# A change to a kernel

A Trainium2 kernel in raw Bass. Each change is traced through the code before it is run; then its result is given, and at the end why.

## The inputs

From the reference program:

~~~python
D_MODEL = 1024
BATCH = 1
SEQ = 512
DEPTH = 2
MEM_LEN = 256
RMS_EPS = 1e-6
POOL_GROUPS = 4
POOL_GROUP_W = D_MODEL // 16
POOL_W = POOL_GROUPS * POOL_GROUP_W
POOL_WINDOWS = (2, 4, 8, 16)
MOBA_HEADS = 4
MOBA_HD = D_MODEL // 16
MOBA_W = MOBA_HEADS * MOBA_HD
MOBA_BLOCK = 256
MOBA_TOPK = 3
MOBA_Q_CHUNK = 16
ROPE_THETA = 500000.0
ROPE_DIMS = MOBA_HD // 4
DN_HEADS = 8
DN_HD = D_MODEL // 16
DN_W = DN_HEADS * DN_HD
DN_CONV = 4
DN_CHUNK = 64
N_BRANCH = 3
OFF_POOL = 0
OFF_MOBA = OFF_POOL + POOL_W
OFF_DN_QKV = OFF_MOBA + 3 * MOBA_W
OFF_DN_BETA = OFF_DN_QKV + 3 * DN_W
OFF_DN_ALPHA = OFF_DN_BETA + DN_HEADS
OFF_DN_Z = OFF_DN_ALPHA + DN_HEADS
OFF_GATE = OFF_DN_Z + DN_W
IN_COLS = OFF_GATE + N_BRANCH * D_MODEL
XA_HEADS = 4
XA_HD = D_MODEL // 8
XA_W = XA_HEADS * XA_HD
DENSE_FF = 2816
N_EXPERTS = 8
MOE_TOPK = 2
EXPERT_FF = DENSE_FF // 2
N_DENSE = (DEPTH + 1) // 2
N_MOE = DEPTH // 2
kernel_name = "hybrid_pool_moba_gdn_moe_block"
~~~

The reference program's inputs, by name, type and shape:

~~~text
x: float32 [1, 512, 1024]
mem: float32 [1, 256, 1024]
positions: int32 [1, 512]
mix_norm_g: float32 [2, 1024]
w_in: float32 [2, 1024, 6160]
pool_w: float32 [2, 4, 64, 64]
pool_scale: float32 [2, 256]
dn_conv_w: float32 [2, 4, 1536]
dn_a_log: float32 [2, 8]
dn_dt_bias: float32 [2, 8]
dn_norm_g: float32 [2, 64]
w_up_pool: float32 [2, 256, 1024]
w_up_moba: float32 [2, 256, 1024]
w_up_dn: float32 [2, 512, 1024]
w_out: float32 [2, 1024, 1024]
xa_norm_g: float32 [2, 1024]
mem_norm_g: float32 [2, 1024]
xa_wq: float32 [2, 1024, 512]
xa_wkv: float32 [2, 1024, 1024]
xa_wo: float32 [2, 512, 1024]
ffn_norm_g: float32 [2, 1024]
dense_w_gate_up: float32 [1, 1024, 5632]
dense_w_down: float32 [1, 2816, 1024]
moe_router: float32 [1, 1024, 8]
moe_w_gate_up: float32 [1, 8, 1024, 2816]
moe_w_down: float32 [1, 8, 1408, 1024]
final_norm_g: float32 [1024]
~~~

## The kernel

This version passes the check below. Parts that the changes do not touch are left out, as marked.

~~~python
from contextlib import ExitStack
import numpy as np
import concourse.bass as bass
from concourse import mybir
F32 = mybir.dt.float32
F32R = mybir.dt.float32r
I32 = mybir.dt.int32
ALU = mybir.AluOpType
ACT = mybir.ActivationFunctionType
AX = mybir.AxisListType
P = 128
SEQ = 512
D = 1024
DEPTH = 2
MEM = 256
KT = D // P
TT = SEQ // P
RMS_EPS = 1e-6
POOL_WINDOWS = (2, 4, 8, 16)
HD = 64
PAIRS = 4
CH = 64
NC = SEQ // CH
MOBA_PAIRS = 2
XH = 4
FF = 1408
FT = FF // P
NE = 8
DENSE_PARTS = 2
UNIT = KT * P
BIG = FT * P
MIX_UNITS = 2 + 2 + MOBA_PAIRS * 2 + PAIRS * 4 + KT * 4 + KT + 4 + XH * 2 + KT // 2
LEVELS = 6
ROPE_HALF = 8
ROPE_THETA = 500000.0
NEG = -1e30
MAGIC = 12582912.0
V_MIXG, V_XAG, V_MEMG, V_FFNG, V_FING = 0, 8, 16, 24, 32
V_CONV = 40
V_POOLS = 88
V_DNG = 90
V_ALOG = 91
V_DTB = 95
V_DENSE = 99
NV = 100
C_ID, C_ONE, C_BONE, C_ROT, C_UB, C_VB = 0, 128, 256, 384, 512, 640
C_V64, C_U64, C_LOW, C_UPI, C_ID64, C_LV1 = 768, 832, 896, 960, 1024, 1088
C_LVT = 1152
C_CAUS = C_LVT + LEVELS * 64
C_CNT = C_CAUS + SEQ
C_FREQ = C_CNT + 2 * SEQ
C_RANK = C_FREQ + 1
C_EPS = C_RANK + NE
NCST = C_EPS + 1
def constants():
    c = np.zeros((P, NCST), np.float32)
    p = np.arange(P)[:, None]
    j = np.arange(P)[None, :]
    same = (p // HD) == (j // HD)
    c[:, C_ID:C_ID + P] = p == j
    c[:, C_ONE:C_ONE + P] = 1
    c[:, C_BONE:C_BONE + P] = same
    jd = j % HD
    c[:, C_ROT:C_ROT + P] = (1.0 * ((p == j - ROPE_HALF) & (jd >= ROPE_HALF) & (jd < 2 * ROPE_HALF))
                             - 1.0 * ((p == j + ROPE_HALF) & (jd < ROPE_HALF)))
    c[:, C_UB:C_UB + P] = same & (p <= j)
    c[:, C_VB:C_VB + P] = same & (p > j)
    r = p % CH
    k = np.arange(CH)[None, :]
    c[:, C_V64:C_V64 + CH] = r > k
    c[:, C_U64:C_U64 + CH] = r <= k
    c[:, C_LOW:C_LOW + CH] = r > k
    c[:, C_UPI:C_UPI + CH] = k >= r
    c[:, C_ID64:C_ID64 + CH] = r == k
    for l in range(LEVELS):
        s = 1 << l
        low = (r // (2 * s) == k // (2 * s)) & (r % (2 * s) >= s) & (k % (2 * s) < s)
        up = (r // (2 * s) == k // (2 * s)) & (k % (2 * s) >= s) & (r % (2 * s) < s)
        if l == 0:
            c[:, C_LV1:C_LV1 + CH] = low
        c[:, C_LVT + l * CH:C_LVT + (l + 1) * CH] = up
    t = np.arange(SEQ)[None, :]
    c[:, C_CAUS:C_CAUS + SEQ] = np.where(t - (SEQ - P) <= p, 0.0, NEG)
    for b in range(2):
        w = np.where(p < HD, POOL_WINDOWS[2 * b], POOL_WINDOWS[2 * b + 1])
        c[:, C_CNT + b * SEQ:C_CNT + (b + 1) * SEQ] = 1.0 / np.minimum(t + 1, w)
    freq = np.power(np.float32(ROPE_THETA), -np.arange(ROPE_HALF, dtype=np.float32) * np.float32(2.0) / np.float32(16))
    d = np.arange(P) % HD
    c[:, C_FREQ] = np.where(d < 2 * ROPE_HALF, freq[d % ROPE_HALF], 0.0)
    c[:, C_RANK:C_RANK + NE] = NE - np.arange(NE)[None, :]
    c[:, C_EPS] = RMS_EPS
    return c
def program(nc, x_t, mem_t, pos, cst, vec, wsm, wst, wdn, out_t):
    ctx = ExitStack()
    with ctx:
        def sb(name, shape, dt=F32):
            return ctx.enter_context(nc.sbuf_tensor(name, shape, dt))
        def sem(name):
            return ctx.enter_context(nc.semaphore(name))
        X = sb("X", [P, KT, SEQ])
        h_hi = sb("h_hi", [P, KT, SEQ], F32R)
        h_lo = sb("h_lo", [P, KT, SEQ], F32R)
        C = sb("C", [P, NCST])
        vecs = sb("vecs", [P, NV])
        NSM = 2 * P + KT * 16 + KT * NE
        wsmall = sb("wsmall", [P, NSM])
        raw = sb("raw", [P, 2, BIG])
        w_hi = sb("w_hi", [P, 2, BIG], F32R)
        w_lo = sb("w_lo", [P, 2, BIG], F32R)
        ropeC = sb("ropeC", [P, SEQ])
        ropeS = sb("ropeS", [P, SEQ])
        rinv = sb("rinv", [P, SEQ])
        tA = sb("tA", [P, SEQ])
        tB = sb("tB", [P, SEQ])
        tC = sb("tC", [P, SEQ])
        tD = sb("tD", [P, SEQ])
        tE = sb("tE", [P, SEQ])
        B_hi = sb("B_hi", [P, FT, SEQ], F32R)
        B_lo = sb("B_lo", [P, FT, SEQ], F32R)
        AR_COLS = 11500
        with ExitStack() as same:
            def first(name, shape, dt):
                return same.enter_context(nc.sbuf_tensor(name, shape, dt))
            M_hi = first("M_hi", [P, KT, SEQ], F32R)
            M_lo = first("M_lo", [P, KT, SEQ], F32R)
        with ExitStack() as same:
            N_hi = first("N_hi", [P, KT, MEM], F32R)
            N_lo = first("N_lo", [P, KT, MEM], F32R)
        AR = sb("AR", [P, AR_COLS])
        at = [0]
        def arena(*shape):
            n = int(np.prod(shape))
            a = AR[:, at[0]:at[0] + n]
            at[0] += n
            assert at[0] <= AR_COLS, at[0]
            if len(shape) == 2:
                return a.rearrange("p (a b) -> p a b", a=shape[0])
            if len(shape) == 3:
                return a.rearrange("p (a b c) -> p a b c", a=shape[0], b=shape[1])
            return a
        ps = ctx.enter_context(nc.psum_tensor("ps", [P, 8, SEQ], F32))
        ident = C[:, C_ID:C_ID + P]
        id64 = C[:, C_ID64:C_ID64 + CH]
        at[0] = 0
# ... lines 145 to 152 left out
        at[0] = 0
        px = [arena(16 + SEQ) for _ in range(2)]
        pw = [arena(16 + SEQ) for _ in range(2)]
        at[0] = 0
# ... lines 157 to 165 left out
        end_cv, at[0] = at[0], at_cv
        XX, MT, P1 = (arena(NC, CH) for _ in range(3))
        at[0] = end_cv
# ... lines 169 to 172 left out
        St = arena(CH)
        vn = arena(CH)
        ost = arena(NC)
        at[0] = 0
        cg = arena(NE, SEQ)
        lg, oh1, oh2, tt1, comb = (arena(TT, NE) for _ in range(5))
        m1, m2, m3 = (arena(TT) for _ in range(3))
        cb = arena(TT, P)
        gu = arena(SEQ)
        at[0] = 2 * KT * MEM
        xv = arena(2, XH * P)
        xvh = arena(2, P)
# ... lines 185 to 190 left out
        at[0] = 0
# ... lines 192 to 199 left out
        raw_full = [sem(f"raw_full{s}") for s in range(2)]
        raw_free = [sem(f"raw_free{s}") for s in range(2)]
        hi_full = [sem(f"hi_full{s}") for s in range(2)]
        split_full = [sem(f"split_full{s}") for s in range(2)]
        split_free = [sem(f"split_free{s}") for s in range(2)]
        pool_own = sem("pool_own")
        act_own = sem("act_own")
        dve_own = sem("dve_own")
        acc_free = [sem(f"acc_free{s}") for s in range(2)]
        to_act = sem("to_act")
        to_dve = sem("to_dve")
        act_pe = sem("act_pe")
        dve_pe = sem("dve_pe")
        act_dve = sem("act_dve")
        dve_act = sem("dve_act")
        dve_sp = sem("dve_sp")
        store_out = sem("store_out")
        block = ctx.enter_context(nc.Block())
        @block.sync
        def _(sp):
            sp.dma_start(C[:, :], cst).then_inc(load_cst, 16)
            sp.dma_start(tA[:, :].bitcast(I32), pos.to_broadcast([P, SEQ])).then_inc(load_pos, 16)
            sp.dma_start(X[:, :, :], x_t).then_inc(load_x, 16)
            for s in range(2):
                sp.sem_inc(raw_free[s], 1)
            with sp.Fori(0, DEPTH) as lay:
                sp.wait_ge(dve_sp, 1).then_inc(dve_sp, -1)
                sp.dma_start(vecs[:, :], vec[bass.ds(lay, 1)].rearrange("a p n -> (a p) n")).then_inc(load_vec, 16)
                sp.dma_start(wsmall[:, :], wsm[bass.ds(lay, 1)].rearrange("a p n -> (a p) n")).then_inc(load_sm, 16)
                with sp.Fori(0, MIX_UNITS // 2) as i:
                    for s in range(2):
                        sp.wait_ge(raw_free[s], 1).then_inc(raw_free[s], -1)
                        sp.dma_start(raw[:, s, 0:UNIT],
                                     wst[bass.ds(lay * (MIX_UNITS + DENSE_PARTS * 2 * FT) + i * 2 + s, 1)]
                                     .rearrange("a p n -> (a p) n")).then_inc(raw_full[s], 16)
                with sp.Fori(0, lay * (NE - DENSE_PARTS) + DENSE_PARTS) as e:
                    with sp.Fori(0, FT) as i:
                        for s in range(2):
                            sp.wait_ge(raw_free[s], 1).then_inc(raw_free[s], -1)
                            sp.dma_start(raw[:, s, 0:UNIT],
                                         wst[bass.ds(lay * (MIX_UNITS + DENSE_PARTS * 2 * FT) + MIX_UNITS
                                                     + e * (2 * FT) + i * 2 + s, 1)]
                                         .rearrange("a p n -> (a p) n")).then_inc(raw_full[s], 16)
                    with sp.Fori(0, KT // 2) as i:
                        for s in range(2):
                            sp.wait_ge(raw_free[s], 1).then_inc(raw_free[s], -1)
                            sp.dma_start(raw[:, s, :],
                                         wdn[bass.ds(lay * (DENSE_PARTS * KT) + e * KT + i * 2 + s, 1)]
                                         .rearrange("a p n -> (a p) n")).then_inc(raw_full[s], 16)
            for s in range(2):
                sp.wait_ge(raw_free[s], 1).then_inc(raw_free[s], -1)
                sp.dma_start(raw[:, s, 0:UNIT], wst[0:1].rearrange("a p n -> (a p) n")).then_inc(raw_full[s], 16)
            sp.wait_ge(dve_sp, 1).then_inc(dve_sp, -1)
            sp.wait_ge(dve_sp, 1).then_inc(dve_sp, -1)
            sp.dma_start(out_t, final).then_inc(store_out, 16)
            sp.wait_ge(store_out, 16)
        @block.gpsimd
        def _(pool):
            def rest(s, n):
                pool.wait_ge(hi_full[s], 1).then_inc(hi_full[s], -1)
                nc.gpsimd.tensor_tensor(w_lo[:, s, 0:n], raw[:, s, 0:n], w_hi[:, s, 0:n].bitcast(F32),
                                        ALU.subtract).then_inc(pool_own, 1)
                pool.wait_ge(pool_own, 1).then_inc(pool_own, -1)
                pool.sem_inc(raw_free[s], 1)
                pool.sem_inc(split_full[s], 1)
            with pool.Fori(0, DEPTH) as lay:
                with pool.Fori(0, MIX_UNITS // 2):
                    for s in range(2):
                        rest(s, UNIT)
                with pool.Fori(0, lay * (NE - DENSE_PARTS) + DENSE_PARTS):
                    with pool.Fori(0, FT):
                        for s in range(2):
                            rest(s, UNIT)
                    with pool.Fori(0, KT // 2):
                        for s in range(2):
                            rest(s, BIG)
        @block.tensor
        def _(pe):
            mm = nc.tensor.matmul
            def prod3(acc, whi, wlo, xhi, xlo, start, stop):
                mm(acc, wlo, xhi, start=start, stop=False)
                mm(acc, whi, xlo, start=False, stop=False)
                return mm(acc, whi, xhi, start=False, stop=stop)
            def unit(s, hi, lo, n=SEQ, nk=KT):
                pe.wait_ge(split_full[s], 1).then_inc(split_full[s], -1)
                pe.wait_ge(acc_free[s], 1).then_inc(acc_free[s], -1)
                for k in range(nk):
                    last = prod3(ps[:, s, 0:n], w_hi[:, s, k * P:(k + 1) * P], w_lo[:, s, k * P:(k + 1) * P],
                                 hi[:, k, 0:n], lo[:, k, 0:n], k == 0, k == nk - 1)
                return last
            def sumsq(n=SEQ):
                for k in range(KT):
                    pe.wait_ge(act_pe, 1).then_inc(act_pe, -1)
                    mm(ps[:, 2, 0:n], C[:, C_ONE:C_ONE + P], (tA, tE)[k % 2][:, 0:n],
                       start=(k == 0), stop=(k == KT - 1)).then_inc(to_act, 1)
            def both(o, a, b, n):
                for h in range(2):
# ... lines 297 to 304 left out
            with pe.Fori(0, DEPTH) as lay:
# ... lines 306 to 366 left out
                with pe.Fori(0, PAIRS):
# ... lines 368 to 377 left out
                    Q, K, V = (qkv[:, i, :] for i in range(3))
# ... lines 379 to 469 left out
                        last.then_inc(to_dve, 1)
                sumsq()
                pe.wait_ge(dve_pe, 1).then_inc(dve_pe, -1)
                for t in range(TT):
                    for k in range(KT):
                        c = 2 * P + KT * 16 + k * NE
                        for part in (h_lo, h_hi):
                            last = mm(ps[:, 4 + t, 0:NE], part[:, k, t * P:(t + 1) * P].bitcast(F32), wsmall[:, c:c + NE],
                                      start=(k == 0 and part is h_lo), stop=(k == KT - 1 and part is h_hi))
                last.then_inc(to_dve, 1)
                with pe.Fori(0, NE):
                    pe.wait_ge(dve_pe, 1).then_inc(dve_pe, -1)
                    for t in range(TT):
                        last = mm(ps[:, 3, t * P:(t + 1) * P], cb[:, t, :], ident, start=True, stop=True)
                    last.then_inc(to_dve, 1)
                pe.wait_ge(dve_pe, 1).then_inc(dve_pe, -1)
                with pe.Fori(0, lay * (NE - DENSE_PARTS) + DENSE_PARTS):
                    with pe.Fori(0, FT):
                        unit(0, h_hi, h_lo).then_inc(to_act, 1)
                        unit(1, h_hi, h_lo).then_inc(to_dve, 1)
                    pe.wait_ge(dve_pe, 1).then_inc(dve_pe, -1)
                    with pe.Fori(0, KT // 2):
                        for s in range(2):
                            unit(s, B_hi, B_lo, nk=FT).then_inc(to_dve, 1)
            sumsq()
        @block.scalar
        def _(act):
            def fn(out, in_, f, *posts, **kw):
                nc.scalar.activation(out, in_, f, **kw).then_inc(act_own, 1)
                act.wait_ge(act_own, 1).then_inc(act_own, -1)
                for p in posts:
                    act.sem_inc(p, 1)
            def rsqrt(out, in_, scale, *posts):
                fn(out, in_, ACT.Ln, scale=scale, bias=C[0:out.shape[0], C_EPS:C_EPS + 1])
                fn(out, out, ACT.Exp, *posts, scale=-0.5)
            def norm(src, n=SEQ):
                for k in range(KT):
                    if k >= 2:
                        act.wait_ge(to_act, 1).then_inc(to_act, -1)
                    fn((tA, tE)[k % 2][:, 0:n], src[:, k, 0:n], ACT.Square, act_pe)
                for _ in range(2):
                    act.wait_ge(to_act, 1).then_inc(to_act, -1)
                rsqrt(rinv[:, 0:n], ps[:, 2, 0:n], 1.0 / D, act_dve)
            def high(s, n=UNIT):
                act.wait_ge(raw_full[s], 16).then_inc(raw_full[s], -16)
                act.wait_ge(split_free[s], 1).then_inc(split_free[s], -1)
                nc.scalar.activation(w_hi[:, s, 0:n], raw[:, s, 0:n], ACT.Copy).then_inc(hi_full[s], 1)
# ... lines 517 to 525 left out
            with act.Fori(0, DEPTH) as lay:
# ... lines 527 to 557 left out
                with act.Fori(0, PAIRS):
# ... lines 559 to 574 left out
                    for l in range(1, LEVELS):
                        act.wait_ge(to_act, 1).then_inc(to_act, -1)
                        fn(P1.rearrange("p a b -> p (a b)"), ps[:, 2, :], ACT.Copy, act_pe)
                    act.wait_ge(to_act, 1).then_inc(to_act, -1)
                    fn(Uu.rearrange("p a b -> p (a b)"), ps[:, 2, :], ACT.Copy)
                    fn(wT.rearrange("p a b -> p (a b)"), ps[:, 3, :], ACT.Copy, act_pe)
                    act.wait_ge(dve_act, 1).then_inc(dve_act, -1)
                    rsqrt(ost, ost, 1.0 / HD, act_dve)
                with act.Fori(0, KT):
                    act.wait_ge(dve_act, 1).then_inc(dve_act, -1)
                    for b, s in enumerate((0, 1, 0)):
                        act.wait_ge(to_act, 1).then_inc(to_act, -1)
                        act.sem_inc(split_free[s], 1)
                        fn(gts[b][:, :], ps[:, s, :], ACT.Sigmoid, acc_free[s], act_dve)
# ... lines 589 to 618 left out
                norm(X)
                act.wait_ge(dve_act, 1).then_inc(dve_act, -1)
                fn(m3, m3, ACT.Exp, act_dve)
                with act.Fori(0, lay * (NE - DENSE_PARTS) + DENSE_PARTS):
                    def hidden(n):
                        act.wait_ge(to_act, 1).then_inc(to_act, -1)
                        act.sem_inc(split_free[0], 1)
                        act.wait_ge(dve_act, 1).then_inc(dve_act, -1)
                        fn(gu, ps[:, 0, :], ACT.Silu, acc_free[0], act_dve)
                        for s in range(2):
                            high(s, n)
                    with act.Fori(0, FT - 1):
                        hidden(UNIT)
                    hidden(BIG)
                    with act.Fori(0, KT // 2 - 1):
                        for s in range(2):
                            high(s, BIG)
                    for s in range(2):
                        high(s, UNIT)
                act.wait_ge(dve_act, 1).then_inc(dve_act, -1)
            act.wait_ge(dve_act, 1).then_inc(dve_act, -1)
            norm(X)
        @block.vector
        def _(dve):
            V = nc.vector
            def v(ins, *posts):
                ins.then_inc(dve_own, 1)
                dve.wait_ge(dve_own, 1).then_inc(dve_own, -1)
                for p in posts:
                    dve.sem_inc(p, 1)
            def parts(src, hi, lo, *posts):
                v(V.tensor_copy(hi, src))
                v(V.tensor_tensor(lo, src, hi.bitcast(F32), ALU.subtract), *posts)
            def tile_of(t, i):
                return t[:, bass.ds(i, 1), :].rearrange("p a n -> p (a n)")
            def norm(src, g, hi, lo, n=SEQ):
                dve.wait_ge(act_dve, 1).then_inc(act_dve, -1)
                for k in range(KT):
                    tmp = (tB, tC)[k % 2][:, 0:n]
                    v(V.scalar_tensor_tensor(out=tmp, in0=src[:, k, 0:n], scalar=vecs[:, g + k:g + k + 1],
                                             in1=rinv[:, 0:n], op0=ALU.mult, op1=ALU.mult))
                    parts(tmp, hi[:, k, 0:n], lo[:, k, 0:n])
                dve.sem_inc(dve_pe, 1)
# ... lines 662 to 685 left out
            with dve.Fori(0, DEPTH) as lay:
# ... lines 687 to 859 left out
                            x = tile_of(X, i * 4 + 2 * s + jj)
                            v(V.tensor_tensor(x, x, ps[:, (s, 2 + s)[jj], :], ALU.add), *((acc_free[s],) if jj else ()))
                dve.sem_inc(dve_act, 1)
                norm(X, V_FFNG, h_hi, h_lo)
                dve.wait_ge(to_dve, 1).then_inc(to_dve, -1)
                v(V.tensor_copy(lg, ps[:, 4:8, 0:NE]))
                rank = C[:, None, C_RANK:C_RANK + NE].to_broadcast([P, TT, NE])
                def spread(m):
                    return m[:, :, None].to_broadcast([P, TT, NE])
# ... lines 869 to 877 left out
                v(V.tensor_tensor(m3, m2, m1, ALU.subtract), dve_act)
                dve.wait_ge(act_dve, 1).then_inc(act_dve, -1)
                v(V.tensor_scalar(m1, m3, 1.0, None, ALU.add))
                v(V.reciprocal(m1, m1))
                v(V.tensor_tensor(m2, m3, m1, ALU.mult))
                v(V.tensor_tensor(oh1, oh1, spread(m1), ALU.mult))
                v(V.tensor_tensor(oh2, oh2, spread(m2), ALU.mult))
                v(V.tensor_tensor(comb, oh1, oh2, ALU.add))
                v(V.tensor_scalar(comb.rearrange("p a b -> p (a b)"), comb.rearrange("p a b -> p (a b)"),
                                  vecs[:, V_DENSE:V_DENSE + 1], None, ALU.max))
                with dve.Fori(0, NE) as e:
                    v(V.tensor_copy(cb, comb[:, :, bass.ds(e, 1)].to_broadcast([P, TT, P])), dve_pe)
                    dve.wait_ge(to_dve, 1).then_inc(to_dve, -1)
                    v(V.tensor_copy(tile_of(cg, e), ps[:, 3, :]))
                dve.sem_inc(dve_pe, 1)
                dve.sem_inc(dve_act, 1)
                with dve.Fori(0, lay * (NE - DENSE_PARTS) + DENSE_PARTS) as e:
                    with dve.Fori(0, FT) as i:
                        dve.wait_ge(act_dve, 1).then_inc(act_dve, -1)
                        dve.wait_ge(to_dve, 1).then_inc(to_dve, -1)
                        dve.sem_inc(split_free[1], 1)
                        v(V.tensor_tensor(tB[:, :], gu, ps[:, 1, :], ALU.mult), acc_free[1], dve_act)
                        v(V.tensor_tensor(tB[:, :], tB[:, :], tile_of(cg, e), ALU.mult))
                        parts(tB[:, :], tile_of(B_hi, i), tile_of(B_lo, i))
                    dve.sem_inc(dve_pe, 1)
                    with dve.Fori(0, KT // 2) as i:
                        for s in range(2):
                            dve.wait_ge(to_dve, 1).then_inc(to_dve, -1)
                            dve.sem_inc(split_free[s], 1)
                            x = tile_of(X, i * 2 + s)
                            v(V.tensor_tensor(x, x, ps[:, s, :], ALU.add), acc_free[s])
                dve.sem_inc(dve_act, 1)
                dve.sem_inc(dve_sp, 1)
            dve.wait_ge(act_dve, 1).then_inc(act_dve, -1)
            for k in range(KT):
                v(V.scalar_tensor_tensor(out=final[:, k, :], in0=X[:, k, :],
# ... lines 914 to 951 left out
def kernel(**inputs):
# ... lines 953 to 955 left out
    stream, down = [], []
    vec = np.zeros((DEPTH, P, NV), np.float32)
    small = np.zeros((DEPTH, P, 2 * P + KT * 16 + KT * NE), np.float32)
    for l in range(DEPTH):
# ... lines 960 to 971 left out
        vec[l, :, V_DNG] = np.concatenate([a["dn_norm_g"][l]] * 2)
        for c, name in ((V_ALOG, "dn_a_log"), (V_DTB, "dn_dt_bias")):
            vec[l, :, c:c + PAIRS] = np.repeat(a[name][l].reshape(PAIRS, 2).T, HD, axis=0)
        vec[l, :, V_DENSE] = 1 - l % 2
        for b in range(4):
            r = slice((b % 2) * HD, (b % 2 + 1) * HD)
            c = (b // 2) * P + (b % 2) * HD
# ... lines 979 to 982 left out
    arrays = {
# ... lines 984 to 986 left out
        "cst": constants(),
        "vec": vec,
        "wsm": small,
        "wst": np.concatenate(stream, axis=0),
        "wdn": np.concatenate(down, axis=0),
    }
    arrays = {k: np.ascontiguousarray(v) for k, v in arrays.items()}
    args = [nc.dram_tensor(k, v.shape, mybir.dt.from_np(v.dtype), kind="ExternalInput").ap() for k, v in arrays.items()]
    out = nc.dram_tensor("out_t", (P, KT, SEQ), F32, kind="ExternalOutput").ap()
# ... lines 996 to 1000 left out
~~~

## The check

Each version is built for the chip and then run in the instruction-level simulator with its race detector on. The run must end, and the outputs must be finite and agree with the reference within bounds. A version can fail by a data race, a semaphore race, a deadlock, NaN or inf, wrong values, a read of memory that it has not written, or a refusal by the build. The simulator fills memory that was never written with NaN and refuses most reads of bytes that still belong to an earlier tile.

## Change 1, to the kernel above

~~~diff
--- before.py
+++ after.py
@@ -27,6 +27,10 @@
 FT = FF // P
 NE = 8
 DENSE_PARTS = 2
+CAP = 256
+PASSES = SEQ // CAP
+NQ = NE * PASSES
+ST = CAP // P
 UNIT = KT * P
 BIG = FT * P
 MIX_UNITS = 2 + 2 + MOBA_PAIRS * 2 + PAIRS * 4 + KT * 4 + KT + 4 + XH * 2 + KT // 2
@@ -41,8 +45,10 @@
 V_DNG = 90
 V_ALOG = 91
 V_DTB = 95
-V_DENSE = 99
-NV = 100
+V_ROUTED = 99
+V_PART = 100
+V_NPART = V_PART + NE
+NV = V_NPART + 1
 C_ID, C_ONE, C_BONE, C_ROT, C_UB, C_VB = 0, 128, 256, 384, 512, 640
 C_V64, C_U64, C_LOW, C_UPI, C_ID64, C_LV1 = 768, 832, 896, 960, 1024, 1088
 C_LVT = 1152
@@ -51,7 +57,13 @@
 C_FREQ = C_CNT + 2 * SEQ
 C_RANK = C_FREQ + 1
 C_EPS = C_RANK + NE
-NCST = C_EPS + 1
+C_SU = C_EPS + 1
+C_SLOT = C_SU + P
+C_JPASS = C_SLOT + CAP
+C_JPART = C_JPASS + NQ
+C_JNUM = C_JPART + NQ
+C_JLT = C_JNUM + NQ + 1
+NCST = C_JLT + NQ * NQ
 def constants():
     c = np.zeros((P, NCST), np.float32)
     p = np.arange(P)[:, None]
@@ -89,6 +101,13 @@
     c[:, C_FREQ] = np.where(d < 2 * ROPE_HALF, freq[d % ROPE_HALF], 0.0)
     c[:, C_RANK:C_RANK + NE] = NE - np.arange(NE)[None, :]
     c[:, C_EPS] = RMS_EPS
+    c[:, C_SU:C_SU + P] = p < j
+    c[:, C_SLOT:C_SLOT + CAP] = np.arange(CAP)
+    q = np.arange(NQ)
+    c[:, C_JPASS:C_JPASS + NQ] = (q % PASSES) * CAP
+    c[:, C_JPART:C_JPART + NQ] = q // PASSES
+    c[:, C_JNUM:C_JNUM + NQ + 1] = np.arange(NQ + 1)
+    c[:, C_JLT:C_JLT + NQ * NQ] = (q[None, :] < q[:, None]).reshape(-1)
     return c
 def program(nc, x_t, mem_t, pos, cst, vec, wsm, wst, wdn, out_t):
     ctx = ExitStack()
@@ -110,6 +129,7 @@
         ropeC = sb("ropeC", [P, SEQ])
         ropeS = sb("ropeS", [P, SEQ])
         rinv = sb("rinv", [P, SEQ])
+        jobs = sb("jobs", [P, NQ + 2], I32)
         tA = sb("tA", [P, SEQ])
         tB = sb("tB", [P, SEQ])
         tC = sb("tC", [P, SEQ])
@@ -126,6 +146,11 @@
         with ExitStack() as same:
             N_hi = first("N_hi", [P, KT, MEM], F32R)
             N_lo = first("N_lo", [P, KT, MEM], F32R)
+        with ExitStack() as same:
+            Y_hi = first("Y_hi", [P, ST, D], F32R)
+            Y_lo = first("Y_lo", [P, ST, D], F32R)
+            Pm = first("Pm", [P, TT, CAP], F32R)
+            PT = first("PT", [P, ST, SEQ], F32R)
         AR = sb("AR", [P, AR_COLS])
         at = [0]
         def arena(*shape):
@@ -173,12 +198,23 @@
         St = arena(CH)
         vn = arena(CH)
         ost = arena(NC)
-        at[0] = 0
-        cg = arena(NE, SEQ)
-        lg, oh1, oh2, tt1, comb = (arena(TT, NE) for _ in range(5))
+        at[0] = 2 * ST * D + TT * CAP + ST * SEQ
+        hF = arena(KT, SEQ)
+        yF = hF[:, :, 0:CAP]
+        lg, oh1, oh2, tt1, comb, mask, rk = (arena(TT, NE) for _ in range(7))
         m1, m2, m3 = (arena(TT) for _ in range(3))
-        cb = arena(TT, P)
-        gu = arena(SEQ)
+        cnt = arena(NE)
+        flag = arena(NQ)
+        jpos = arena(NQ)
+        jw = arena(NQ, NQ)
+        jw2 = arena(NQ + 1, NQ)
+        jpart = arena(NQ + 1)
+        jbase = arena(NQ + 1)
+        jn = arena(1)
+        rj = arena(TT)
+        cj = arena(TT)
+        ws = arena(ST)
+        gu, hid = tB[:, 0:CAP], tC[:, 0:CAP]
         at[0] = 2 * KT * MEM
         xv = arena(2, XH * P)
         xvh = arena(2, P)
@@ -214,6 +250,11 @@
         dve_act = sem("dve_act")
         dve_sp = sem("dve_sp")
         store_out = sem("store_out")
+        dve_pool = sem("dve_pool")
+        pool_dve = sem("pool_dve")
+        H_hi = h_hi[:, :, :].rearrange("p (t a) s -> p t (a s)", a=2)
+        H_lo = h_lo[:, :, :].rearrange("p (t a) s -> p t (a s)", a=2)
+        hg, hh = B_lo, B_hi
         block = ctx.enter_context(nc.Block())
         @block.sync
         def _(sp):
@@ -222,33 +263,33 @@
             sp.dma_start(X[:, :, :], x_t).then_inc(load_x, 16)
             for s in range(2):
                 sp.sem_inc(raw_free[s], 1)
+            for s in range(2):
+                sp.wait_ge(raw_free[s], 1).then_inc(raw_free[s], -1)
+                sp.dma_start(raw[:, s, 0:UNIT], wst[s:s + 1].rearrange("a p n -> (a p) n")).then_inc(raw_full[s], 16)
             with sp.Fori(0, DEPTH) as lay:
                 sp.wait_ge(dve_sp, 1).then_inc(dve_sp, -1)
                 sp.dma_start(vecs[:, :], vec[bass.ds(lay, 1)].rearrange("a p n -> (a p) n")).then_inc(load_vec, 16)
                 sp.dma_start(wsmall[:, :], wsm[bass.ds(lay, 1)].rearrange("a p n -> (a p) n")).then_inc(load_sm, 16)
-                with sp.Fori(0, MIX_UNITS // 2) as i:
+                wbase = lay * (MIX_UNITS + DENSE_PARTS * 2 * FT)
+                dbase = lay * (DENSE_PARTS * KT)
+                def load_pair(src, at, n):
                     for s in range(2):
                         sp.wait_ge(raw_free[s], 1).then_inc(raw_free[s], -1)
-                        sp.dma_start(raw[:, s, 0:UNIT],
-                                     wst[bass.ds(lay * (MIX_UNITS + DENSE_PARTS * 2 * FT) + i * 2 + s, 1)]
-                                     .rearrange("a p n -> (a p) n")).then_inc(raw_full[s], 16)
-                with sp.Fori(0, lay * (NE - DENSE_PARTS) + DENSE_PARTS) as e:
-                    with sp.Fori(0, FT) as i:
-                        for s in range(2):
-                            sp.wait_ge(raw_free[s], 1).then_inc(raw_free[s], -1)
-                            sp.dma_start(raw[:, s, 0:UNIT],
-                                         wst[bass.ds(lay * (MIX_UNITS + DENSE_PARTS * 2 * FT) + MIX_UNITS
-                                                     + e * (2 * FT) + i * 2 + s, 1)]
-                                         .rearrange("a p n -> (a p) n")).then_inc(raw_full[s], 16)
+                        sp.dma_start(raw[:, s, 0:n], src[bass.ds(at + s, 1)].rearrange("a p n -> (a p) n")) \
+                            .then_inc(raw_full[s], 16)
+                with sp.Fori(0, MIX_UNITS // 2 - 1) as i:
+                    load_pair(wst, wbase + 2 + i * 2, UNIT)
+                load_pair(wst, wbase + MIX_UNITS, UNIT)
+                sp.wait_ge(dve_sp, 1).then_inc(dve_sp, -1)
+                n_jobs = sp.value_load(jobs[0:1, NQ + 1:NQ + 2], min_val=1, max_val=NQ)
+                with sp.Fori(0, n_jobs) as j:
+                    e = sp.value_load(jobs[0:1, bass.ds(j, 1)], min_val=0, max_val=NE - 1)
+                    with sp.Fori(0, FT - 1) as i:
+                        load_pair(wst, wbase + MIX_UNITS + e * (2 * FT) + 2 + i * 2, UNIT)
                     with sp.Fori(0, KT // 2) as i:
-                        for s in range(2):
-                            sp.wait_ge(raw_free[s], 1).then_inc(raw_free[s], -1)
-                            sp.dma_start(raw[:, s, :],
-                                         wdn[bass.ds(lay * (DENSE_PARTS * KT) + e * KT + i * 2 + s, 1)]
-                                         .rearrange("a p n -> (a p) n")).then_inc(raw_full[s], 16)
-            for s in range(2):
-                sp.wait_ge(raw_free[s], 1).then_inc(raw_free[s], -1)
-                sp.dma_start(raw[:, s, 0:UNIT], wst[0:1].rearrange("a p n -> (a p) n")).then_inc(raw_full[s], 16)
+                        load_pair(wdn, dbase + e * KT + i * 2, BIG)
+                    e1 = sp.value_load(jobs[0:1, bass.ds(j + 1, 1)], min_val=0, max_val=NE)
+                    load_pair(wst, wbase + MIX_UNITS + e1 * (2 * FT), UNIT)
             sp.wait_ge(dve_sp, 1).then_inc(dve_sp, -1)
             sp.wait_ge(dve_sp, 1).then_inc(dve_sp, -1)
             sp.dma_start(out_t, final).then_inc(store_out, 16)
@@ -262,17 +303,21 @@
                 pool.wait_ge(pool_own, 1).then_inc(pool_own, -1)
                 pool.sem_inc(raw_free[s], 1)
                 pool.sem_inc(split_full[s], 1)
-            with pool.Fori(0, DEPTH) as lay:
+            for s in range(2):
+                rest(s, UNIT)
+            with pool.Fori(0, DEPTH):
                 with pool.Fori(0, MIX_UNITS // 2):
                     for s in range(2):
                         rest(s, UNIT)
-                with pool.Fori(0, lay * (NE - DENSE_PARTS) + DENSE_PARTS):
-                    with pool.Fori(0, FT):
-                        for s in range(2):
-                            rest(s, UNIT)
-                    with pool.Fori(0, KT // 2):
-                        for s in range(2):
-                            rest(s, BIG)
+                pool.wait_ge(dve_pool, 1).then_inc(dve_pool, -1)
+                n_jobs = pool.value_load(jobs[0:1, NQ + 1:NQ + 2], min_val=1, max_val=NQ)
+                with pool.Fori(0, n_jobs):
+                    pool.sem_inc(pool_dve, 1)
+                    with pool.Fori(0, FT) as i:
+                        pool.wait_ge(dve_pool, 1).then_inc(dve_pool, -1)
+                        t = hh[:, bass.ds(i, 1), :].rearrange("p a n -> p (a n)")
+                        nc.gpsimd.tensor_tensor(t[:, CAP:2 * CAP], hid, t[:, 0:CAP].bitcast(F32),
+                                                ALU.subtract).then_inc(pool_dve, 1)
         @block.tensor
         def _(pe):
             mm = nc.tensor.matmul
@@ -286,6 +331,13 @@
                 for k in range(nk):
                     last = prod3(ps[:, s, 0:n], w_hi[:, s, k * P:(k + 1) * P], w_lo[:, s, k * P:(k + 1) * P],
                                  hi[:, k, 0:n], lo[:, k, 0:n], k == 0, k == nk - 1)
+                return last
+            def narrow(s, src, nk):
+                pe.wait_ge(split_full[s], 1).then_inc(split_full[s], -1)
+                pe.wait_ge(acc_free[s], 1).then_inc(acc_free[s], -1)
+                for k in range(nk):
+                    last = prod3(ps[:, s, 0:CAP], w_hi[:, s, k * P:(k + 1) * P], w_lo[:, s, k * P:(k + 1) * P],
+                                 src[:, k, 0:CAP], src[:, k, CAP:2 * CAP], k == 0, k == nk - 1)
                 return last
             def sumsq(n=SEQ):
                 for k in range(KT):
@@ -470,27 +522,87 @@
                         last.then_inc(to_dve, 1)
                 sumsq()
                 pe.wait_ge(dve_pe, 1).then_inc(dve_pe, -1)
+                for i in range(2 * TT):
+                    t, b = i // 2, 2 + i % 2
+                    if i >= 2:
+                        pe.wait_ge(dve_pe, 1).then_inc(dve_pe, -1)
+                    for a in range(4):
+                        last = nc.tensor.transpose(ps[:, b, a * P:(a + 1) * P],
+                                                   hF[:, (i % 2) * 4 + a, t * P:(t + 1) * P], ident)
+                    last.then_inc(to_dve, 1)
                 for t in range(TT):
                     for k in range(KT):
                         c = 2 * P + KT * 16 + k * NE
-                        for part in (h_lo, h_hi):
-                            last = mm(ps[:, 4 + t, 0:NE], part[:, k, t * P:(t + 1) * P].bitcast(F32), wsmall[:, c:c + NE],
-                                      start=(k == 0 and part is h_lo), stop=(k == KT - 1 and part is h_hi))
+                        last = mm(ps[:, 4 + t, 0:NE], hF[:, k, t * P:(t + 1) * P], wsmall[:, c:c + NE],
+                                  start=(k == 0), stop=(k == KT - 1))
                 last.then_inc(to_dve, 1)
-                with pe.Fori(0, NE):
-                    pe.wait_ge(dve_pe, 1).then_inc(dve_pe, -1)
-                    for t in range(TT):
-                        last = mm(ps[:, 3, t * P:(t + 1) * P], cb[:, t, :], ident, start=True, stop=True)
+                for _ in range(3):
+                    pe.wait_ge(dve_pe, 1).then_inc(dve_pe, -1)
+                for t in range(TT):
+                    for u in range(t + 1):
+                        mm(ps[:, 4, t * NE:(t + 1) * NE], C[:, C_SU:C_SU + P] if u == t else C[:, C_ONE:C_ONE + P],
+                           mask[:, u, :], start=(u == 0), stop=(u == t))
+                for u in range(TT):
+                    last = mm(ps[:, 4, TT * NE:(TT + 1) * NE], C[:, C_ONE:C_ONE + P], mask[:, u, :],
+                              start=(u == 0), stop=(u == TT - 1))
+                last.then_inc(to_dve, 1)
+                pe.wait_ge(dve_pe, 1).then_inc(dve_pe, -1)
+                n_jobs = pe.value_load(jobs[0:1, NQ + 1:NQ + 2], min_val=1, max_val=NQ)
+                with pe.Fori(0, n_jobs):
+                    pe.wait_ge(dve_pe, 1).then_inc(dve_pe, -1)
+                    for f in range(KT):
+                        b = 2 + f % 4
+                        if f >= 4:
+                            if f % 2:
+                                pe.wait_ge(dve_pe, 1).then_inc(dve_pe, -1)
+                            else:
+                                pe.wait_ge(act_pe, 1).then_inc(act_pe, -1)
+                        for h, part in enumerate((H_hi, H_lo)):
+                            for t in range(TT):
+                                last = mm(ps[:, b, h * CAP:(h + 1) * CAP], part[:, t, f * P:(f + 1) * P], Pm[:, t, :],
+                                          start=(t == 0), stop=(t == TT - 1))
+                        last.then_inc(to_dve if f % 2 else to_act, 1)
+                    for st in range(ST):
+                        for t in range(TT):
+                            last = nc.tensor.transpose(ps[:, 6 + st, t * P:(t + 1) * P],
+                                                       Pm[:, t, st * P:(st + 1) * P].bitcast(F32), ident)
+                        last.then_inc(to_act, 1)
+                    for _ in range(2):
+                        pe.wait_ge(dve_pe, 1).then_inc(dve_pe, -1)
+                    for _ in range(4):
+                        pe.wait_ge(act_pe, 1).then_inc(act_pe, -1)
+                    for st in range(ST):
+                        for t in range(TT):
+                            last = mm(ps[:, 6, st:st + 1], Pm[:, t, st * P:(st + 1) * P].bitcast(F32), cj[:, t:t + 1],
+                                      start=(t == 0), stop=(t == TT - 1))
                     last.then_inc(to_dve, 1)
-                pe.wait_ge(dve_pe, 1).then_inc(dve_pe, -1)
-                with pe.Fori(0, lay * (NE - DENSE_PARTS) + DENSE_PARTS):
                     with pe.Fori(0, FT):
-                        unit(0, h_hi, h_lo).then_inc(to_act, 1)
-                        unit(1, h_hi, h_lo).then_inc(to_dve, 1)
+                        narrow(0, hg, KT).then_inc(to_act, 1)
+                        narrow(1, hg, KT).then_inc(to_dve, 1)
                     pe.wait_ge(dve_pe, 1).then_inc(dve_pe, -1)
                     with pe.Fori(0, KT // 2):
                         for s in range(2):
-                            unit(s, B_hi, B_lo, nk=FT).then_inc(to_dve, 1)
+                            narrow(s, hh, FT).then_inc(to_act, 1)
+                    pe.wait_ge(act_pe, 1).then_inc(act_pe, -1)
+                    for i in range(2 * ST):
+                        st, half = i // 2, i % 2
+                        for a in range(4):
+                            last = nc.tensor.transpose(ps[:, 2 + i, a * P:(a + 1) * P],
+                                                       yF[:, half * 4 + a, st * P:(st + 1) * P], ident)
+                        last.then_inc(to_act, 1)
+                    for i in range(2 * ST):
+                        pe.wait_ge(dve_pe, 1).then_inc(dve_pe, -1)
+                    for f in range(KT):
+                        b = (6, 7, 2, 3, 4, 5)[f % 6]
+                        if f >= 6:
+                            pe.wait_ge(dve_pe, 1).then_inc(dve_pe, -1)
+                        for part in (Y_lo, Y_hi):
+                            for st in range(ST):
+                                last = mm(ps[:, b, :], part[:, st, f * P:(f + 1) * P], PT[:, st, :],
+                                          start=(part is Y_lo and st == 0), stop=(part is Y_hi and st == ST - 1))
+                        last.then_inc(to_dve, 1)
+                    for f in range(6):
+                        pe.wait_ge(dve_pe, 1).then_inc(dve_pe, -1)
             sumsq()
         @block.scalar
         def _(act):
@@ -503,6 +615,7 @@
                 fn(out, in_, ACT.Ln, scale=scale, bias=C[0:out.shape[0], C_EPS:C_EPS + 1])
                 fn(out, out, ACT.Exp, *posts, scale=-0.5)
             def norm(src, n=SEQ):
+                act.preload_act_table_set("natural_log_exp_and_others")
                 for k in range(KT):
                     if k >= 2:
                         act.wait_ge(to_act, 1).then_inc(to_act, -1)
@@ -580,6 +693,7 @@
                     fn(wT.rearrange("p a b -> p (a b)"), ps[:, 3, :], ACT.Copy, act_pe)
                     act.wait_ge(dve_act, 1).then_inc(dve_act, -1)
                     rsqrt(ost, ost, 1.0 / HD, act_dve)
+                act.preload_act_table(ACT.Sigmoid)
                 with act.Fori(0, KT):
                     act.wait_ge(dve_act, 1).then_inc(dve_act, -1)
                     for b, s in enumerate((0, 1, 0)):
@@ -619,23 +733,33 @@
                 norm(X)
                 act.wait_ge(dve_act, 1).then_inc(dve_act, -1)
                 fn(m3, m3, ACT.Exp, act_dve)
-                with act.Fori(0, lay * (NE - DENSE_PARTS) + DENSE_PARTS):
-                    def hidden(n):
+                act.preload_act_table(ACT.Silu)
+                act.wait_ge(dve_act, 1).then_inc(dve_act, -1)
+                n_jobs = act.value_load(jobs[0:1, NQ + 1:NQ + 2], min_val=1, max_val=NQ)
+                with act.Fori(0, n_jobs):
+                    for f in range(0, KT, 2):
+                        act.wait_ge(to_act, 1).then_inc(to_act, -1)
+                        fn(hg[:, f, :], ps[:, 2 + f % 4, :], ACT.Copy, act_pe)
+                    for st in range(ST):
+                        act.wait_ge(to_act, 1).then_inc(to_act, -1)
+                        fn(PT[:, st, :], ps[:, 6 + st, :], ACT.Copy, act_pe)
+                    with act.Fori(0, FT):
                         act.wait_ge(to_act, 1).then_inc(to_act, -1)
                         act.sem_inc(split_free[0], 1)
                         act.wait_ge(dve_act, 1).then_inc(dve_act, -1)
-                        fn(gu, ps[:, 0, :], ACT.Silu, acc_free[0], act_dve)
+                        fn(gu, ps[:, 0, 0:CAP], ACT.Silu, acc_free[0], act_dve)
+                    act.wait_ge(dve_act, 1).then_inc(dve_act, -1)
+                    with act.Fori(0, KT // 2) as i:
                         for s in range(2):
-                            high(s, n)
-                    with act.Fori(0, FT - 1):
-                        hidden(UNIT)
-                    hidden(BIG)
-                    with act.Fori(0, KT // 2 - 1):
-                        for s in range(2):
-                            high(s, BIG)
-                    for s in range(2):
-                        high(s, UNIT)
-                act.wait_ge(dve_act, 1).then_inc(dve_act, -1)
+                            act.wait_ge(to_act, 1).then_inc(to_act, -1)
+                            act.sem_inc(split_free[s], 1)
+                            fn(yF[:, bass.ds(i * 2 + s, 1), :].rearrange("p a n -> p (a n)"), ps[:, s, 0:CAP],
+                               ACT.Copy, acc_free[s])
+                    act.sem_inc(act_pe, 1)
+                    for i in range(2 * ST):
+                        st, half = i // 2, i % 2
+                        act.wait_ge(to_act, 1).then_inc(to_act, -1)
+                        fn(Y_hi[:, st, half * SEQ:(half + 1) * SEQ], ps[:, 2 + i, :], ACT.Copy, act_dve, scale=ws[:, st:st + 1])
             act.wait_ge(dve_act, 1).then_inc(dve_act, -1)
             norm(X)
         @block.vector
@@ -860,7 +984,15 @@
                             x = tile_of(X, i * 4 + 2 * s + jj)
                             v(V.tensor_tensor(x, x, ps[:, (s, 2 + s)[jj], :], ALU.add), *((acc_free[s],) if jj else ()))
                 dve.sem_inc(dve_act, 1)
-                norm(X, V_FFNG, h_hi, h_lo)
+                dve.wait_ge(act_dve, 1).then_inc(act_dve, -1)
+                for k in range(KT):
+                    v(V.scalar_tensor_tensor(out=hF[:, k, :], in0=X[:, k, :], scalar=vecs[:, V_FFNG + k:V_FFNG + k + 1],
+                                             in1=rinv[:, :], op0=ALU.mult, op1=ALU.mult))
+                dve.sem_inc(dve_pe, 1)
+                for i in range(2 * TT):
+                    dve.wait_ge(to_dve, 1).then_inc(to_dve, -1)
+                    c = slice((i % 2) * SEQ, (i % 2 + 1) * SEQ)
+                    parts(ps[:, 2 + i % 2, :], H_hi[:, i // 2, c], H_lo[:, i // 2, c], dve_pe)
                 dve.wait_ge(to_dve, 1).then_inc(to_dve, -1)
                 v(V.tensor_copy(lg, ps[:, 4:8, 0:NE]))
                 rank = C[:, None, C_RANK:C_RANK + NE].to_broadcast([P, TT, NE])
@@ -880,32 +1012,86 @@
                 v(V.tensor_scalar(m1, m3, 1.0, None, ALU.add))
                 v(V.reciprocal(m1, m1))
                 v(V.tensor_tensor(m2, m3, m1, ALU.mult))
+                v(V.tensor_tensor(mask, oh1, oh2, ALU.add))
                 v(V.tensor_tensor(oh1, oh1, spread(m1), ALU.mult))
                 v(V.tensor_tensor(oh2, oh2, spread(m2), ALU.mult))
                 v(V.tensor_tensor(comb, oh1, oh2, ALU.add))
-                v(V.tensor_scalar(comb.rearrange("p a b -> p (a b)"), comb.rearrange("p a b -> p (a b)"),
-                                  vecs[:, V_DENSE:V_DENSE + 1], None, ALU.max))
-                with dve.Fori(0, NE) as e:
-                    v(V.tensor_copy(cb, comb[:, :, bass.ds(e, 1)].to_broadcast([P, TT, P])), dve_pe)
+                every = vecs[:, None, V_PART:V_PART + NE].to_broadcast([P, TT, NE])
+                for m in (comb, mask):
+                    v(V.scalar_tensor_tensor(out=m, in0=m, scalar=vecs[:, V_ROUTED:V_ROUTED + 1], in1=every,
+                                             op0=ALU.mult, op1=ALU.add), *((dve_pe,) if m is mask else ()))
+                dve.wait_ge(to_dve, 1).then_inc(to_dve, -1)
+                v(V.scalar_tensor_tensor(out=rk, in0=ps[:, 4, 0:TT * NE].rearrange("p (a b) -> p a b", a=TT), scalar=1.0,
+                                         in1=mask, op0=ALU.add, op1=ALU.mult))
+                v(V.tensor_scalar(rk, rk, 1.0, None, ALU.subtract))
+                v(V.tensor_copy(cnt, ps[:, 4, TT * NE:(TT + 1) * NE]))
+                v(V.tensor_tensor(flag.rearrange("p (a b) -> p a b", a=NE), cnt[:, :, None].to_broadcast([P, NE, PASSES]),
+                                  C[:, C_JPASS:C_JPASS + NQ].rearrange("p (a b) -> p a b", a=NE), ALU.is_gt))
+                v(V.memset(flag[:, 0:1], 1.0))
+                v(V.tensor_tensor(jw, C[:, C_JLT:C_JLT + NQ * NQ].rearrange("p (a b) -> p a b", a=NQ),
+                                  flag[:, None, :].to_broadcast([P, NQ, NQ]), ALU.mult))
+                v(V.tensor_reduce(jpos, jw, AX.X, ALU.add))
+                v(V.tensor_reduce(jn, flag, AX.X, ALU.add))
+                for table, col in ((jpart, C_JPART), (jbase, C_JPASS)):
+                    v(V.tensor_tensor(jw2, jpos[:, None, :].to_broadcast([P, NQ + 1, NQ]),
+                                      C[:, C_JNUM:C_JNUM + NQ + 1, None].to_broadcast([P, NQ + 1, NQ]), ALU.is_equal))
+                    for w in (flag, C[:, col:col + NQ]):
+                        v(V.tensor_tensor(jw2, jw2, w[:, None, :].to_broadcast([P, NQ + 1, NQ]), ALU.mult))
+                    v(V.tensor_reduce(table, jw2, AX.X, ALU.add))
+                v(V.tensor_scalar(jw2[:, :, 0], C[:, C_JNUM:C_JNUM + NQ + 1], jn[:, 0:1], vecs[:, V_NPART:V_NPART + 1],
+                                  ALU.is_equal, ALU.mult))
+                v(V.tensor_tensor(jobs[:, 0:NQ + 1], jpart, jw2[:, :, 0], ALU.add))
+                v(V.tensor_copy(jobs[:, NQ + 1:NQ + 2], jn), dve_sp, dve_pe, dve_act, dve_pool)
+                def split(s, n):
+                    dve.wait_ge(raw_full[s], 16).then_inc(raw_full[s], -16)
+                    v(V.tensor_copy(w_hi[:, s, 0:n], raw[:, s, 0:n]))
+                    v(V.tensor_tensor(w_lo[:, s, 0:n], raw[:, s, 0:n], w_hi[:, s, 0:n].bitcast(F32), ALU.subtract),
+                      raw_free[s], split_full[s])
+                n_jobs = dve.value_load(jobs[0:1, NQ + 1:NQ + 2], min_val=1, max_val=NQ)
+                with dve.Fori(0, n_jobs) as j:
+                    e = dve.value_load(jobs[0:1, bass.ds(j, 1)], min_val=0, max_val=NE - 1)
+                    v(V.tensor_scalar(rj, rk[:, :, bass.ds(e, 1)].rearrange("p a b -> p (a b)"), jbase[:, bass.ds(j, 1)],
+                                      None, ALU.subtract))
+                    v(V.tensor_copy(cj, comb[:, :, bass.ds(e, 1)].rearrange("p a b -> p (a b)")))
+                    for t in range(TT):
+                        v(V.tensor_scalar(Pm[:, t, :], C[:, C_SLOT:C_SLOT + CAP], rj[:, t:t + 1], None, ALU.is_equal))
+                    dve.sem_inc(dve_pe, 1)
+                    for f in range(1, KT, 2):
+                        dve.wait_ge(to_dve, 1).then_inc(to_dve, -1)
+                        v(V.tensor_copy(hg[:, f, :], ps[:, 2 + f % 4, :]), dve_pe)
                     dve.wait_ge(to_dve, 1).then_inc(to_dve, -1)
-                    v(V.tensor_copy(tile_of(cg, e), ps[:, 3, :]))
-                dve.sem_inc(dve_pe, 1)
-                dve.sem_inc(dve_act, 1)
-                with dve.Fori(0, lay * (NE - DENSE_PARTS) + DENSE_PARTS) as e:
-                    with dve.Fori(0, FT) as i:
+                    v(V.tensor_copy(ws, ps[:, 6, 0:ST]))
+                    dve.sem_inc(dve_act, 1)
+                    def hidden(i, n):
+                        dve.wait_ge(split_free[0], 1).then_inc(split_free[0], -1)
+                        split(0, n)
                         dve.wait_ge(act_dve, 1).then_inc(act_dve, -1)
                         dve.wait_ge(to_dve, 1).then_inc(to_dve, -1)
-                        dve.sem_inc(split_free[1], 1)
-                        v(V.tensor_tensor(tB[:, :], gu, ps[:, 1, :], ALU.mult), acc_free[1], dve_act)
-                        v(V.tensor_tensor(tB[:, :], tB[:, :], tile_of(cg, e), ALU.mult))
-                        parts(tB[:, :], tile_of(B_hi, i), tile_of(B_lo, i))
+                        dve.wait_ge(pool_dve, 1).then_inc(pool_dve, -1)
+                        v(V.tensor_tensor(hid, gu, ps[:, 1, 0:CAP], ALU.mult), acc_free[1], dve_act)
+                        v(V.tensor_copy(hh[:, bass.ds(i, 1), 0:CAP].rearrange("p a n -> p (a n)"), hid), dve_pool)
+                        split(1, n)
+                    with dve.Fori(0, FT - 1) as i:
+                        hidden(i, UNIT)
+                    hidden(FT - 1, BIG)
+                    dve.wait_ge(pool_dve, 1).then_inc(pool_dve, -1)
                     dve.sem_inc(dve_pe, 1)
-                    with dve.Fori(0, KT // 2) as i:
+                    with dve.Fori(0, KT // 2 - 1):
                         for s in range(2):
-                            dve.wait_ge(to_dve, 1).then_inc(to_dve, -1)
-                            dve.sem_inc(split_free[s], 1)
-                            x = tile_of(X, i * 2 + s)
-                            v(V.tensor_tensor(x, x, ps[:, s, :], ALU.add), acc_free[s])
+                            dve.wait_ge(split_free[s], 1).then_inc(split_free[s], -1)
+                            split(s, BIG)
+                    for s in range(2):
+                        dve.wait_ge(split_free[s], 1).then_inc(split_free[s], -1)
+                        split(s, UNIT)
+                    for i in range(2 * ST):
+                        st, half = i // 2, i % 2
+                        c = slice(half * SEQ, (half + 1) * SEQ)
+                        dve.wait_ge(act_dve, 1).then_inc(act_dve, -1)
+                        v(V.scalar_tensor_tensor(out=Y_lo[:, st, c], in0=ps[:, 2 + i, :], scalar=ws[:, st:st + 1],
+                                                 in1=Y_hi[:, st, c].bitcast(F32), op0=ALU.mult, op1=ALU.subtract), dve_pe)
+                    for f in range(KT):
+                        dve.wait_ge(to_dve, 1).then_inc(to_dve, -1)
+                        v(V.tensor_tensor(X[:, f, :], X[:, f, :], ps[:, (6, 7, 2, 3, 4, 5)[f % 6], :], ALU.add), dve_pe)
                 dve.sem_inc(dve_act, 1)
                 dve.sem_inc(dve_sp, 1)
             dve.wait_ge(act_dve, 1).then_inc(act_dve, -1)
@@ -972,7 +1158,9 @@
         vec[l, :, V_DNG] = np.concatenate([a["dn_norm_g"][l]] * 2)
         for c, name in ((V_ALOG, "dn_a_log"), (V_DTB, "dn_dt_bias")):
             vec[l, :, c:c + PAIRS] = np.repeat(a[name][l].reshape(PAIRS, 2).T, HD, axis=0)
-        vec[l, :, V_DENSE] = 1 - l % 2
+        vec[l, :, V_ROUTED] = l % 2
+        vec[l, :, V_PART:V_PART + DENSE_PARTS] = 1 - l % 2
+        vec[l, :, V_NPART] = NE if l % 2 else DENSE_PARTS
         for b in range(4):
             r = slice((b % 2) * HD, (b % 2 + 1) * HD)
             c = (b // 2) * P + (b % 2) * HD
@@ -987,7 +1175,7 @@
         "cst": constants(),
         "vec": vec,
         "wsm": small,
-        "wst": np.concatenate(stream, axis=0),
+        "wst": np.concatenate(stream + [stream[0][0:1]] * 2, axis=0),
         "wdn": np.concatenate(down, axis=0),
     }
     arrays = {k: np.ascontiguousarray(v) for k, v in arrays.items()}
~~~

### Trace

1. Hunks in order.
- Constants: CAP=256, PASSES=2, NQ=16, ST=2. `vecs` grows to 109 columns. C gains SU, SLOT, JPASS, JPART, JNUM, JLT, so NCST=3771.
- `jobs` [P,18] int32. Y_hi, Y_lo, Pm, PT are laid under AR. The arena now holds hF, the routing tables and ws; gu and hid move to tB and tC.
- New semaphores dve_pool, pool_dve. H views of h_hi/h_lo; hg=B_lo, hh=B_hi.
- SP: first pair loaded early, then a job loop driven by values from `jobs`.
- Pool: one leading `rest` pair; in jobs it computes the low part of hid.
- PE: token transposes, rank matmuls, gather, narrow units, scatter on banks 2-7.
- ACT: table preloads, hg/PT/yF/Y_hi copies, gu's Silu.
- DVE: job tables, weight split, Y_lo, add into X.
- Host: new vec columns, two spare wst rows.

2. Space. Does it fit? Arena: 6144 + 4096 (hF) + 224 + 12 + 8 + 16 + 16 + 256 + 272 + 17 + 17 + 1 + 4 + 4 + 2 = 11089, below 11500. The overlay Y_hi..PT is 2048+2048+1024+1024 = 6144, exactly where hF begins. SBUF in bytes: X, h_hi, h_lo 49152; C 15084; vecs 436; wsmall 1792; raw and w 33792; eight SEQ tiles 16384; jobs 72; B 45056; AR 46000. The sum is 207768 against about 208 KiB. The printed tensors fit.

3. Job table. With flag[0] forced to 1, job 0 is part 0, pass 0, which agrees with SP's blind `load_pair(wst, wbase + MIX_UNITS, UNIT)`. Dense layer: cnt=512 for parts 0 and 1, flags q=0..3, jpos 0,1,2,3, jn=4; jobs = 0,0,1,1,2. The entry at jn comes from V_NPART. With e1=2, row MIX_UNITS+44 is layer 1's first unit. In layer 1 e1=8 reaches the two appended rows. The read j+1 is at most 16, and the count sits in column 17. wdn rows reach 16+56+6+1=79 of 80. Bounds close.

4. Weight stream. Are pairs balanced? Per job SP loads 10 UNIT, 4 BIG, 1 UNIT. DVE splits 10 UNIT (`hidden(i, UNIT)`), 1 BIG, 3 BIG, 1 UNIT. Sizes and order match. split_free[0]: ACT gives 11 in hidden and 4 in down; DVE takes 11, 3 and 1. split_free[1]: 4 given, 4 taken; in hidden its reuse is covered by to_dve. ACT's `high` calls in the mixture part are partly left out. Pool's leading pair plus MIX_UNITS//2 per layer is one pair ahead, as is SP.

5. Could DVE take a split_free meant for ACT's last `high`? DVE reaches the job loop only after to_dve from PE, which follows `sumsq`, which follows ACT's norm, issued after those waits. Closed by `norm(X)`.

6. Routing on PE. dve_pe: eight from `parts`, six taken in the i loop, then two plus mask's one make `range(3)`. Bank 4 holds four rank groups and a count group, opened one after another on different columns. The Trainium skill's PSUM page says first_mm clears bits, not data, so finished columns survive. The mask post follows the lg copy out of bank 4. Closed.

7. Job gather. f=4..7 reuse banks 2-5 behind act_pe, dve_pe, act_pe, dve_pe. Leftovers: DVE gave 4, 2 taken, then `range(2)`; ACT gave 4+2, 2 taken, then `range(4)`. The ws matmul into bank 6 follows ACT's PT copies. Scatter: dve_pe gives 4 for Y_lo and 8 for X, and PE takes 4, 2 and 6. Balanced.

8. dve_act: one for jobs, per job 1+11; ACT takes one, then 11+1. The layer-end increment stays over for the next `wait_ge(dve_act, 1)`, as in the old counts. dve_sp gains one give and one take per layer. Closed.

9. pool_dve. Per job Pool gives `pool.sem_inc(pool_dve, 1)` and then eleven through `ALU.subtract).then_inc(pool_dve, 1)`; DVE takes eleven in `hidden` and one more before `dve.sem_inc(dve_pe, 1)`. The count is 12 and 12. Which increment meets which wait? Trip 0: the opening sem_inc meets hidden(0). Pool then waits dve_pool, runs subtract 0, and its completion meets hidden(1). Middle trip 5: subtract 4 meets it, and Pool cannot issue 5 before the next dve_pool. So far one candidate each.

10. Last trip, i=10: hidden(10) is met by subtract 9; DVE writes hh[10,0:256] and posts dve_pool. Pool passes its wait and issues subtract 10 to the engine. The inner loop ends and, in a dense layer with jn=4, the outer loop begins job 1 at once with `pool.sem_inc(pool_dve, 1)`. No wait stands between the subtract and that sem_inc. `rest` has `pool.wait_ge(pool_own, 1)` in that place; the job loop has none.

11. Does Pool's queue order hold the sem_inc back until the subtract has finished? The Trainium skill's PSUM page separates engine instructions from sequencer-only ones: the sequencer waits for prior instructions to be dispatched, not to complete, so a trailing sequencer increment is not a completion signal. Job 1's sem_inc may therefore raise pool_dve to 1 while subtract 10 is running. DVE's closing `dve.wait_ge(pool_dve, 1)` for job 0 can be met by either increment.

12. Consequence. DVE then posts dve_pe, and `narrow(s, hh, FT)` reads hh[:,10,256:512], which Pool is still writing. The k=10 read comes late in PE's unit, so values may come right, but nothing orders the two. The late completion of subtract 10 then serves job 1's hidden(0). The ambiguous wait occurs at every boundary between jobs, first between jobs 0 and 1 of layer 0. The last job has no following sem_inc in its layer.

13. Other places. hid in tC is rewritten only behind pool_dve; gu in tB behind dve_act. yF overlays hF, whose router reads ended before to_dve. Y_hi and PT rewrites follow PE's posts. Pool's operands are all SBUF, so the engine can reach them. Scalar pointers are fp32. One-hot gathers keep hi and lo parts, so accuracy is not in doubt.

14. Weighing. Tables, stream, banks and counts close. The one open place is pool_dve at a job boundary: two unordered increments for one wait, with a data race on hh behind it. The semaphore ambiguity is met before the matmul read. The forecast is a semaphore race; the remaining doubt is whether the loop edge orders Pool's sequencer behind its engine.

Verdict before the run: it fails with a semaphore race (chance of passing: 27 in 100).

### Result

The version failed with a semaphore race.

~~~text
SemaphoreRace: DVE (I-4006) waits for semaphore $130 pool_dve >= 1, which can be met by Pool (I-311) (incremented it to 1) and also by Pool (I-303) (incremented it to 2): on hardware the wait may pass after either.
~~~

## Trying a fix

Steps 10 and 11 found this. DVE's wait (I-4006) on $130 pool_dve has two unordered Pool candidates: by that account, I-311 is the completing subtract, I-303 the next job's `sem_inc`. The repair must make Pool wait for each subtract before it increments pool_dve.

~~~diff
--- before.py
+++ after.py
@@ -318,5 +318,7 @@
                         t = hh[:, bass.ds(i, 1), :].rearrange("p a n -> p (a n)")
                         nc.gpsimd.tensor_tensor(t[:, CAP:2 * CAP], hid, t[:, 0:CAP].bitcast(F32),
-                                                ALU.subtract).then_inc(pool_dve, 1)
+                                                ALU.subtract).then_inc(pool_own, 1)
+                        pool.wait_ge(pool_own, 1).then_inc(pool_own, -1)
+                        pool.sem_inc(pool_dve, 1)
         @block.tensor
         def _(pe):
~~~

Each subtract now ends in `pool_own` before Pool posts pool_dve, so the next job's opening increment is ordered after the one that the closing wait counts. The 12 gives and 12 takes per job stay, and `pool_own` returns to zero each time, as in `rest`. No space changes. The remaining risk is a later fault in job 1 onward or layer 1, which the first run never reached; the printed handovers of the other semaphores close. Chance of passing: 83 in 100.

The patched version passed the check.

The pass, in the simulator and not on a chip, confirms the order and the counts through both layers. The patch cures the fault, giving up the overlap of a job's last subtract with the next opening increment. "must make Pool wait for each subtract" overstates: only a job's last needs it, since `dve_pool` paces the others. "which the first run never reached" is too wide: Pool had already run a next job's opening increment, and the message does not show how far the other engines came.

## Why change 1 failed

The rule comes from the message: a wait of `pool_dve` >= 1 must not be satisfiable by either of two unordered increments. A second increment is harmless when it is ordered after the wait, or after the increment that the wait counts; one that could meet the wait in place of the counted increment races when it is ordered after neither. Before the change Pool's only compute was in `rest`, where the wait on `pool_own` stood before both bare increments.

The Trainium skill's PSUM page says the sequencer waits only for dispatch, so a chip may pass DVE early and let `narrow(s, hh, FT)` read hh before the last low half lands: a missing order, so harm is possible (wrong values not run).

The trace in hindsight. The forecast was right, for the right cause. Steps 10 and 11 decided it, and both hold. Recounted: 12 `pool_dve` increments and 12 waits per job; the arena is 11089 columns; the printed tensors sum to 207768 bytes. The result settles step 14's doubt: the checker does not take the loop edge as ordering Pool's sequencer behind its engine. The hh race of step 12 was not reported; the patched version orders that access too. Step 4 rested partly on left-out `high` calls.

To carry over. When one semaphore is raised both by an engine instruction's completion and by a bare `sem_inc`, check each place where the two become adjacent, loop boundaries included. Equal counts do not order them. For a wait that the completion alone is to meet, a bare increment issued behind the instruction must be ordered after the instruction's completion, as here, or after the wait that counts that completion.
